# A change to a kernel

A Trainium2 kernel in raw Bass. Each change is traced through the code before it is run; then its result is given, and at the end why.

## The inputs

From the reference program:

~~~python
D_MODEL = 1024
BATCH = 1
SEQ = 512
DEPTH = 1
CHUNK = 64
D_MIX = D_MODEL
GM_GROUPS = 8
GM_GROUP_DIM = 64
GM_WIDTH = GM_GROUPS * GM_GROUP_DIM
GM_BLOCK = 128
DN_HEADS = 4
DN_HEAD_DIM = 128
DN_WIDTH = DN_HEADS * DN_HEAD_DIM
DN_CONV = 4
D_IN = 2 * GM_WIDTH + 4 * DN_WIDTH + 2 * DN_HEADS
D_FF = 2816
EPS = 1e-6
N_META = 16
BLOCK = 128
PAD = BLOCK - N_META
HEAD_DIM = 64
SB_HEADS = 8
SB_WIDTH = SB_HEADS * HEAD_DIM
SWA_Q_HEADS = 16
SWA_KV_HEADS = 2
SWA_GROUP = SWA_Q_HEADS // SWA_KV_HEADS
SWA_WIDTH = SWA_Q_HEADS * HEAD_DIM
SWA_KV_WIDTH = SWA_KV_HEADS * HEAD_DIM
WINDOW = 128
ROPE_THETA = 10000.0
RMS_EPS = 1e-6
SPLITS = (SB_WIDTH, SB_WIDTH, SB_WIDTH, SWA_WIDTH, SWA_KV_WIDTH, SWA_KV_WIDTH, SB_WIDTH, SWA_WIDTH, D_MODEL, D_MODEL)
IN_COLS = sum(SPLITS)
_drawn_inputs = setup_inputs
def setup_inputs(seed=0):
    out = dict(first_inputs(seed))
    for name, value in second_inputs(seed + 1).items():
        if name != "x":
            out[name + "_2"] = value
    return out
def setup_inputs(seed=0):
    import zlib
    import numpy as np
    out = dict(_drawn_inputs(seed))
    spreads = {}
    factors = {'gm_ln_g': 3.445,
     'gm_ln_b': 8.0,
     'dn_norm': 3.304,
     'ffn2_norm': 3.352,
     'norm_gain_2': 8.0,
     'attn_sinks_2': 8.0,
     'final_norm_gain_2': 2.702}
    for name, (base, spread) in spreads.items():
        noise = np.random.default_rng([zlib.crc32(name.encode()), seed]).standard_normal(out[name].shape)
        drawn = base * np.exp(spread * noise) if base else spread * noise
        out[name] = __import__('jax').numpy.asarray(drawn.astype(out[name].dtype))
    for name, factor in factors.items():
        out[name] = (out[name] * factor).astype(out[name].dtype)
    return out
~~~

## The kernel

This version passes the check below. Parts that the changes do not touch are left out, as marked.

~~~python
from contextlib import ExitStack
import numpy as np
import concourse.bass as bass
from concourse import mybir
P = 128
F32 = mybir.dt.float32
F32R = mybir.dt.float32r
ALU = mybir.AluOpType
ACT = mybir.ActivationFunctionType
AX_X = mybir.AxisListType.X
T = 512
D = 1024
KD = D // P
TT = T // P
FF = 2816
FP = FF // (2 * P)
SLAB = 2048
SC = SLAB // KD
META = 16
TM = META + T
CH = 64
NC = T // CH
H = 4
LEVELS = 6
GG = 8
HD = 64
# ... lines 27 to 31 left out
N_MIX = N_FFN1 + 3 * FP
# ... lines 33 to 39 left out
N_SLABS = N_OUT2 + 4
def constants():
    i, j = np.arange(P)[:, None], np.arange(P)[None, :]
    same = i // CH == j // CH
# ... lines 44 to 52 left out
    half = HD // 2
# ... lines 54 to 70 left out
def program(nc, a, out):
    with ExitStack() as ctx:
        sem = lambda name: ctx.enter_context(nc.semaphore(name))
        cursor = [(nc.sbuf_base + 31) // 32 * 32]
        def sb(name, shape, dt=F32):
            t = nc.alloc_sbuf_tensor_at(name, shape, dt, offset=cursor[0])
            cursor[0] += (4 * int(np.prod(shape[1:])) + 31) // 32 * 32
            return t
# ... lines 79 to 93 left out
        rtok = sb("rtok", [P, TT])
        sq = sb("sq", [P, 2, T])
        smalls_at = cursor[0]
        sumsq = sb("sumsq", [P, TM])
        gs = sb("gs", [P, 2, T])
        hf = sb("hf", [P, 2, T])
# ... lines 100 to 113 left out
        cumT, same, half0, half1 = (mixm[:, n] for n in range(4))
# ... lines 115 to 120 left out
        ya = sb("ya", [P, 4, T])
# ... lines 122 to 128 left out
        vb = sb("vb", [P, H, T])
# ... lines 130 to 141 left out
        S = sb("S", [P, 2, T])
        vtok_at = cursor[0]
        vtok = sb("vtok", [P, TT, T])
# ... lines 145 to 163 left out
        yh = lambda k: ya_hi[:, k] if k < 4 else yb_hi[:, k - 4]
# ... lines 165 to 167 left out
        s_e, s_beta, s_a, s_t, s_g, s_ea = (sm[:, n] for n in range(6))
# ... lines 169 to 175 left out
        Qs = sb("Qs", [P, 4, T])
        Ks = sb("Ks", [P, 4, TM])
        Vs = sb("Vs", [P, TT, T])
# ... lines 179 to 183 left out
        Vw = sb("Vw", [P, TT, P])
        Vwm = sb("Vwm", [META, P])
        attm = sb("attm", [P, 1408])
        scan_mask, neg_diag, win_mask, meta_mask = attm[:, 0:512], attm[:, 512:640], attm[:, 640:896], attm[:, 896:1408]
# ... lines 188 to 192 left out
        cosT, sinT = ropec[:, 5 * P:5 * P + TM], ropec[:, 5 * P + TM:]
        kraw = sb("kraw", [P, TM])
        cursor[0] = work_at
# ... lines 196 to 201 stand in the diff
        cursor[0] = region
        g_lowt = sb("g_lowt", [P, 12, T])
# ... lines 204 to 209 left out
        assert cursor[0] <= nc.sbuf_usable_end
# ... lines 211 to 213 left out
        ost = sb("ost", [P, TT, D])
        gain_row = sb("gain_row", [P, D])
        gt = lambda t: g_lowt[:, t] if t < 12 else g_hight[:, t - 12]
        banks = [ctx.enter_context(nc.psum_tensor(f"bank{i}", [P, 512], F32)) for i in range(8)]
# ... lines 218 to 223 left out
        x_loaded = [sem(f"x_loaded{t}") for t in range(TT)]
        consts, hvec_in, rows_in, row0_in = sem("consts"), sem("hvec_in"), sem("rows_in"), sem("row0_in")
        slab_loaded = [sem("slab_loaded0"), sem("slab_loaded1")]
        hi_done, split_done = sem("hi_done"), sem("split_done")
        eighths = sem("eighths")
        xT_mm, x_ready, cols_ready = sem("xT_mm"), sem("x_ready"), sem("cols_ready")
        sq_done, acc_done, stat_mm, ln_done, rstd_done = (
            sem(s) for s in ("sq_done", "acc_done", "stat_mm", "ln_done", "rstd_done"))
        xhi_done, xlo_done, gain_done = sem("xhi_done"), sem("xlo_done"), sem("gain_done")
        rt_mm, rt_done, r4_st, r4_ln, f_done = sem("rt_mm"), sem("rt_done"), sem("r4_st"), sem("r4_ln"), sem("f_done")
        meta_act, meta_dve, meta_mm, meta_loaded = sem("meta_act"), sem("meta_dve"), sem("meta_mm"), sem("meta_loaded")
        out_done = sem("out_done")
        f_gate, f_up, f_silu, f_mul, f_hi, f_lo = (sem(s) for s in ("f_gate", "f_up", "f_silu", "f_mul", "f_hi", "f_lo"))
        mix_in, lnc_in = sem("mix_in"), sem("lnc_in")
        rw_done, conv_step, conv_done, qkv_done = sem("rw_done"), sem("conv_step"), sem("conv_done"), sem("qkv_done")
        ba_split, ba_mm, act_sm, dve_sm, cum_mm = sem("ba_split"), sem("ba_mm"), sem("act_sm"), sem("dve_sm"), sem("cum_mm")
        ws_mm, ws_done = sem("ws_mm"), sem("ws_done")
        l2sq, l2mm, l2rn, l2n, va_done = sem("l2sq"), sem("l2mm"), sem("l2rn"), sem("l2n"), sem("va_done")
        r_mm, kq_mm, kt_mm, vt_mm = sem("r_mm"), sem("kq_mm"), sem("kt_mm"), sem("vt_mm")
        rs_done, er_done, exp_done = sem("rs_done"), sem("er_done"), sem("exp_done")
        arg_done, at_done, qd_done, l_done, tok_done, vb_done = (
            sem(s) for s in ("arg_done", "at_done", "qd_done", "l_done", "tok_done", "vb_done"))
        ln_st, ln_act, ln_app = sem("ln_st"), sem("ln_act"), sem("ln_app")
        m_done, t_init, z_mm0, pp_mm, pp_copy, zt_mm, z_sub, t_sub = (
            sem(s) for s in ("m_done", "t_init", "z_mm0", "pp_mm", "pp_copy", "zt_mm", "z_sub", "t_sub"))
        nw_mm, nw_done, sgu_mm, ya_done = sem("nw_mm"), sem("nw_done"), sem("sgu_mm"), sem("ya_done")
        fz_ev = sem("fz_ev")
        vn_mm, vn_done, su_mm, s_done, o_mm, f_ev, ya_mul = (
            sem(s) for s in ("vn_mm", "vn_done", "su_mm", "s_done", "o_mm", "f_ev", "ya_mul"))
        ob_done, ob_sq, ob_mm, ob_rn, ob_nrm, yb_done, y_hi, y_lo = (
            sem(s) for s in ("ob_done", "ob_sq", "ob_mm", "ob_rn", "ob_nrm", "yb_done", "y_hi", "y_lo"))
        att_in, kr_mm, kr_st, kr_done, rot_mm, rp_st, rope_done = (
            sem(s) for s in ("att_in", "kr_mm", "kr_st", "kr_done", "rot_mm", "rp_st", "rope_done"))
        zm_mm, am_st, gm_st, z_mm, a_st, d_st, g_done, w_done, x_mm, e_done, pv_mm = (
            sem(s) for s in ("zm_mm", "am_st", "gm_st", "z_mm", "a_st", "d_st", "g_done", "w_done", "x_mm", "e_done", "pv_mm"))
        tm_done, wm_done, xm_mm, em_done, pvm_mm, o1_done, f2_ev = (
            sem(s) for s in ("tm_done", "wm_done", "xm_mm", "em_done", "pvm_mm", "o1_done", "f2_ev"))
        zsilu, bz_done = sem("zsilu"), sem("bz_done")
        z2_mm, s_st, s2_done, p2_done, n_st, pn_done, x2_mm, e2_done, pv2_mm, o2_done = (
# ... lines 263 to 269 stand in the diff
            return banks[(4 if s < 2 else 0) + t][:, SC * (s % 2):SC * (s % 2) + SC]
        def gain(q, d):
# ... lines 272 to 277 left out
        vwf = gs[:].rearrange("p a b -> p (a b)")[:, 0:TM]
        w3 = lambda u: (gs[:, 0], gs[:, 1], hf[:, 0])[u % 3]
        block = ctx.enter_context(nc.Block())
        @block.sync
        def _(sp):
# ... lines 283 to 287 left out
            def ffn(n0, wg, wu, wd):
# ... lines 289 to 291 left out
                if n0:
                    load(n0, g[:, :, 0:SC])
                load(n0 + 1, u[:, :, 0:SC])
                with sp.Fori(1, FP) as i:
                    load(n0 + 2 * i, g[:, :, bass.ds(i * SC, SC)], n0 % 2)
                    load(n0 + 2 * i + 1, u[:, :, bass.ds(i * SC, SC)], (n0 + 1) % 2)
# ... lines 298 to 343 left out
            for t in range(TT):
                sp.wait_ge(ost_v, 2 * t + 2)
                sp.dma_start(ov[t], ost[:, t]).then_inc(out_done, 16)
            sp.wait_ge(out_done, 16 * TT)
        @block.gpsimd
        def _(pool):
            parts = pool.alloc_register("high_parts")
            def split(n, slot, loads):
                pool.wait_ge(slab_loaded[slot], 16 * loads)
                if not isinstance(n, int) or n >= 2:
                    pool.wait_ge(eighths, 8 * (n - 1))
                done = n + 1
                if not isinstance(n, int):
                    pool.reg_add(parts, parts, 1)
                    done = parts
                nc.gpsimd.tensor_scalar(w_hi[:, slot], raw[:, slot], 1.0, 0.0, ALU.mult, ALU.add).then_inc(hi_done, 1)
                pool.wait_ge(hi_done, done)
                nc.gpsimd.tensor_tensor(w_lo[:, slot], raw[:, slot], w_hi[:, slot].bitcast(F32), ALU.subtract).then_inc(split_done, 1)
            pool.wait_ge(split_done, 1)
            split(1, 1, 1)
            def slabs(n0, n1):
                pool.reg_mov(parts, n0)
# ... lines 366 to 375 stand in the diff
                if h >= 2:
                    pool.wait_ge(at_done, h - 1)
# ... lines 378 to 383 stand in the diff
            for t in range(TT):
                nc.gpsimd.tensor_scalar(vtok[:, t], vtok[:, t], mv[:, t, 0:1], rln[:, t:t + 1], ALU.subtract, ALU.mult).then_inc(ln_app, 1)
            for step, op in ((0, ALU.mult), (1, ALU.add)):
# ... lines 387 to 394 stand in the diff
            A = nc.scalar.activation
            def high(q, d):
                act.wait_ge(x_ready, 8 * q + d + 1)
                nc.scalar.mul(xn_hi[:, d, META:TM], xT[:, d], gain(q, d)).then_inc(xhi_done, 1)
            def square(q, d):
                if 8 * q + d >= 2:
                    act.wait_ge(acc_done, 8 * q + d - 1)
                A(sq[:, d % 2], xT[:, d], ACT.Square).then_inc(sq_done, 1)
            def root(q):
                act.preload_act_table_set("natural_log_exp_and_others")
                act.wait_ge(stat_mm, q + 1)
                A(rstd[:], banks[4][:], ACT.Ln, bias=epsc, scale=1.0 / D).then_inc(ln_done, 1)
                act.wait_ge(ln_done, q + 1)
                A(rstd[:], rstd[:], ACT.Exp, scale=-0.5).then_inc(rstd_done, 1)
# ... lines 409 to 413 left out
            def ffn(base):
                def pair(i, guard):
                    for f in range(2):
                        act.wait_ge(f_gate, base + 2 * i + f + 1)
                        A(gs[:, f], gs[:, f], ACT.Silu).then_inc(f_silu, 1)
                    for f in range(2):
                        act.wait_ge(f_mul, base + 2 * i + f + 1)
                        dst = h_hi[:, bass.ds(2 * i + f, 1), :] if guard else h_hi[:, f:f + 1, :]
                        nc.scalar.copy(dst.rearrange("p a t -> p (a t)"), hf[:, f]).then_inc(f_hi, 1)
                pair(0, False)
                if base == 0:
                    act.wait_ge(meta_dve, 2)
                    nc.scalar.copy(xn_hi[:, :, 0:META], meta_f[:]).then_inc(meta_act, 1)
# ... lines 427 to 457 left out
            for j in range(12):
                if j == 8:
# ... lines 460 to 463 left out
                    A(hp(s_e), ba[:, 0:4], ACT.Exp, scale=-1.0).then_inc(act_sm, 1)
                    act.wait_ge(dve_sm, 2)
                    A(s_t, s_a, ACT.Abs).then_inc(act_sm, 1)
                    act.wait_ge(act_sm, 2)
                    A(s_t, s_t, ACT.Exp, scale=-1.0).then_inc(act_sm, 1)
                    act.wait_ge(act_sm, 3)
                    A(s_t, s_t, ACT.Ln, bias=1.0).then_inc(act_sm, 1)
                    A(s_ea[:, 0:4], hvec[:, 1], ACT.Exp).then_inc(act_sm, 1)
                    act.wait_ge(dve_sm, 7)
                    A(s_eg, s_c[:, 0], ACT.Exp).then_inc(act_sm, 1)
                    act.wait_ge(dve_sm, 9)
                    A(s_kd, s_kd, ACT.Exp).then_inc(act_sm, 1)
                    A(egl[:], s_c[:, 2:4], ACT.Exp).then_inc(act_sm, 1)
                    def l2_root(i):
# ... lines 478 to 480 left out
                        A(gs[:, i % 2], banks[4 + i % 2][:], ACT.Ln, bias=epsc).then_inc(l2rn, 1)
                        act.wait_ge(l2rn, 2 * i + 1)
                        A(gs[:, i % 2], gs[:, i % 2], ACT.Exp, scale=-0.5).then_inc(l2rn, 1)
                    for i in range(9):
                        if i < 8:
                            act.wait_ge(qkv_done, i + 1)
                            if i >= 2:
                                act.wait_ge(l2mm, i - 1)
                            A(sq[:, i % 2], qkv[:, i], ACT.Square).then_inc(l2sq, 1)
                        if i:
                            l2_root(i - 1)
# ... lines 492 to 503 stand in the diff
                    act.wait_ge(arg_done, 2 * h)
                    act.wait_ge(er_done, h)
                else:
                    act.wait_ge(l2n, 8)
                nc.scalar.copy(gs[:, 0], banks[2][:]).then_inc(rs_done, 1)
# ... lines 509 to 511 left out
                A(gs[:, 1], gs[:, 0], ACT.Exp).then_inc(er_done, 1)
                for part, bias in ((0, s_ngc), (1, s_c[:, 0])):
                    act.wait_ge(arg_done, 2 * h + part + 1)
                    for p in range(4):
# ... lines 516 to 521 stand in the diff
                    A(rln[:], mv[:, :, 1], ACT.Ln, bias=epsc).then_inc(ln_act, 1)
                    act.wait_ge(ln_act, 1)
                    A(rln[:], rln[:], ACT.Exp, scale=-0.5).then_inc(ln_act, 1)
                for level in range(1, LEVELS):
                    for hh in range(2):
# ... lines 527 to 529 left out
                            act.wait_ge(zt_mm, n - 1)
                        nc.scalar.copy(Pp[:, hh], banks[hh][:]).then_inc(pp_copy, 1)
            for h in range(H):
# ... lines 533 to 545 stand in the diff
                    act.wait_ge(ob_done, h + 1)
                    if h >= 2:
                        act.wait_ge(ob_mm, h - 1)
                    A(sq[:, h % 2], vb[:, h], ACT.Square).then_inc(ob_sq, 1)
                if h:
# ... lines 551 to 554 left out
                    A(gs[:, e % 2], banks[4 + e % 2][:], ACT.Ln, bias=epsc, scale=1.0 / P).then_inc(ob_rn, 1)
                    act.wait_ge(ob_rn, 2 * e + 1)
                    A(gs[:, e % 2], gs[:, e % 2], ACT.Exp, scale=-0.5).then_inc(ob_rn, 1)
            for h in range(H):
                act.wait_ge(yb_done, h + 1)
                nc.scalar.copy(yh(4 + h), vb[:, h]).then_inc(y_hi, 1)
            norm(2)
            ffn(2 * FP)
            for d in range(KD):
                high(3, d)
                act.wait_ge(acc_done, 24 + 2 * d)
                A(sq[:, 0], xT[:, d], ACT.Square).then_inc(sq_done, 1)
                A(sq[:, 1], xT[:, d], ACT.Square, scale=cols[:, V_FIN1 + d:V_FIN1 + d + 1]).then_inc(sq_done, 1)
            root(3)
            act.wait_ge(r4_st, 2)
            A(gs[:, 1], gs[:, 1], ACT.Ln, bias=epsc, scale=1.0 / D).then_inc(r4_ln, 1)
            act.wait_ge(r4_ln, 1)
            A(gs[:, 1], gs[:, 1], ACT.Exp, scale=-0.5).then_inc(r4_ln, 1)
            act.wait_ge(rt_done, 2)
            for s in range(2):
                for t in range(TT):
                    if t % 2 == 0:
                        act.wait_ge(eighths, 8 * (N_P2 + 4 + s) + 2 * t + 4)
                    nc.scalar.mul(Vs[:, t, s * SC:(s + 1) * SC], banks[4 + t // 2][:, SC * (t % 2):SC * (t % 2) + SC], rtok[:, t:t + 1]).then_inc(pt_ev, 1)
                nc.scalar.copy(Vm[:, s * SC:(s + 1) * SC], banks[6][0:META, 0:SC]).then_inc(pt_ev, 1)
            act.wait_ge(vw_mm, 2)
# ... lines 581 to 594 stand in the diff
                    n = (u % 4 + 1) * P
                    act.wait_ge(z_mm, u + 1)
                    if u >= 2:
                        act.wait_ge(g_done, u - 1)
                    A(sq[:, u % 2, 0:n], banks[u % 2][:, 0:n], ACT.Abs).then_inc(a_st, 1)
                    act.wait_ge(a_st, 3 * u + 1)
                    A(sq[:, u % 2, 0:n], sq[:, u % 2, 0:n], ACT.Exp, scale=-1.0).then_inc(a_st, 1)
                    act.wait_ge(a_st, 3 * u + 2)
                    A(sq[:, u % 2, 0:n], sq[:, u % 2, 0:n], ACT.Ln, bias=1.0).then_inc(a_st, 1)
                u = step - 1
                if 0 <= u < 32:
                    n = (u % 4 + 1) * P
                    act.wait_ge(g_done, u + 1)
                    A(w3(u)[:, 0:n], w3(u)[:, 0:n], ACT.Exp).then_inc(w_done, 1)
                    if u % 4 == 3:
                        h = u // 4
                        act.wait_ge(tm_done, h + 1)
                        A(wm[:, h % 2], wm[:, h % 2], ACT.Exp).then_inc(wm_done, 1)
                u = step - 2
                if 0 <= u < 32:
# ... lines 615 to 618 left out
                    nc.scalar.copy(wT[:, u % 2, 0:n], banks[2 + u % 2][:, 0:n]).then_inc(e_done, 1)
                    if u % 4 == 3:
# ... lines 621 to 624 left out
                        nc.scalar.copy(wTm[:], banks[5][0:META, :]).then_inc(em_done, 1)
# ... lines 626 to 688 left out
        def _(dve):
# ... lines 690 to 717 left out
            def ffn(base, n0, q):
                def pair(i, guard):
# ... lines 720 to 858 left out
            for g in range(2):
                for hh in range(2):
# ... lines 861 to 866 left out
                    V.tensor_tensor(quarters(Tm[:, hh]), over4(ident), quarters(Mm[:, hh]), ALU.subtract).then_inc(t_init, 1)
                for hh in range(2):
                    h = 2 * g + hh
                    dve.wait_ge(z_mm0, h + 1)
                    V.tensor_tensor(quarters(Z[:, h]), over4(ident), quarters(banks[2 + hh][:]), ALU.subtract).then_inc(z_sub, 1)
                for level in range(LEVELS):
# ... lines 873 to 880 left out
                    for hh in range(2 if level else 0):
# ... lines 882 to 885 left out
                            dve.wait_ge(z_sub, g * 2 * LEVELS + hh + 1)
                        V.tensor_tensor(Z[:, h], Z[:, h], banks[2 + hh][:], ALU.subtract).then_inc(z_sub, 1)
# ... lines 888 to 894 stand in the diff
                        dve.wait_ge(ln_st, 4)
                        for t in range(TT):
                            V.bn_aggr(mv[:, t], st6[:, t]).then_inc(ln_st, 1)
            for m in range(4):
                dve.wait_ge(sgu_mm, m + 1)
                V.tensor_tensor(quarters(ya[:, m]), quarters(banks[m][:]), over4(bs[:, m]), ALU.add).then_inc(ya_done, 1)
            def ya_low(m):
                dve.wait_ge(y_hi, m + 1)
                V.tensor_tensor(yl(m), ya[:, m], yh(m).bitcast(F32), ALU.subtract).then_inc(y_lo, 1)
            for c in range(NC):
                r = slice(CH * (c % 2), CH * (c % 2) + CH)
                dve.wait_ge(vn_mm, c + 1)
                V.tensor_copy(vnew[r], banks[4][r]).then_inc(vn_done, 1)
                if c < NC - 1:
# ... lines 909 to 911 left out
                    else:
                        dve.wait_ge(s_done, c)
                        for h in range(H):
                            hc = slice(h * P, (h + 1) * P)
                            ins = V.scalar_tensor_tensor(out=S[:, (c + 1) % 2, hc], in0=S[:, c % 2, hc],
                                                         scalar=egl[:, c % 2, 4 * h + c // 2:4 * h + c // 2 + 1], in1=banks[5][:, hc],
                                                         op0=ALU.mult, op1=ALU.add)
                        ins.then_inc(s_done, 1)
                if 1 <= c <= 4:
                    dve.wait_ge(f_ev, c)
                    dve.wait_ge(ya_done, c)
# ... lines 923 to 936 stand in the diff
                                       op0=ALU.mult, op1=ALU.mult).then_inc(ob_nrm, 1)
                dve.wait_ge(ob_nrm, h + 1)
                dve.wait_ge(f_ev, 4 + h + 1)
                V.tensor_tensor(vb[:, h], vb[:, h], zT[:, h], ALU.mult).then_inc(yb_done, 1)
            for h in range(H):
                dve.wait_ge(y_hi, 4 + h + 1)
                dve.wait_ge(yb_done, h + 1)
                V.tensor_tensor(yl(4 + h), vb[:, h], yh(4 + h).bitcast(F32), ALU.subtract).then_inc(y_lo, 1)
            for m in range(KD + 1):
                if m < KD:
                    dve.wait_ge(eighths, 8 * N_OUT1 + 4 * m + 4)
                    V.tensor_tensor(xT[:, m], xT[:, m], banks[m % 4][:], ALU.add).then_inc(x_ready, 1)
# ... lines 949 to 952 left out
            V.tensor_tensor(gs[:, 1], banks[5][:], rstd[:], ALU.mult).then_inc(r4_st, 1)
            dve.wait_ge(r4_st, 1)
            V.tensor_tensor(gs[:, 1], gs[:, 1], rstd[:], ALU.mult).then_inc(r4_st, 1)
            V.memset(factor[:, 0:META], 1.0).then_inc(f_done, 1)
            dve.wait_ge(r4_ln, 2)
            V.tensor_tensor(factor_t, rstd[:], gs[:, 1], ALU.mult).then_inc(f_done, 1)
            dve.wait_ge(f_done, 2)
            for j in range(4):
                dve.wait_ge(eighths, 8 * N_P2 + 4 * j + 4)
                V.scalar_tensor_tensor(out=Qs[:, j], in0=banks[j][:], scalar=0.125, in1=factor_t, op0=ALU.mult, op1=ALU.mult).then_inc(pq_ev, 1)
                if j == 0:
                    token_factor(2)
            for j in range(6):
                dst = Ks[:, j] if j < 4 else kraw[:] if j == 4 else vwf
                dve.wait_ge(eighths, 8 * (N_P2 + 2) + 4 * j + 4 if j < 4 else 8 * (N_P2 + 6) + 4 * (j - 4) + 4)
# ... lines 968 to 976 left out
            def rope_k(g):
# ... lines 978 to 981 left out
                for half in range(2):
                    hc = slice(264 * half, 264 * half + 264)
                    V.tensor_tensor(hf[:, half, 0:264], banks[(5, 7)[half]][:, 0:264], sinT[:, hc], ALU.mult).then_inc(kr_st, 1)
                    V.tensor_tensor(Kw[:, g, hc], banks[2 + half][:, 0:264], cosT[:, hc], ALU.mult).then_inc(kr_st, 1)
                for half in range(2):
                    hc = slice(264 * half, 264 * half + 264)
                    dve.wait_ge(kr_st, 4 * g + 2 * half + 2)
                    V.tensor_tensor(Kw[:, g, hc], Kw[:, g, hc], hf[:, half, 0:264], ALU.add).then_inc(kr_done, 1)
            def q_ev(j):
                dve.wait_ge(eighths, 8 * (N_P2 + 7) + 4 * j + 4)
# ... lines 992 to 994 left out
                else:
                    dve.wait_ge(vw_mm, 2)
                V.scalar_tensor_tensor(out=gs[:, j % 2], in0=banks[j % 2][:], scalar=0.125, in1=factor_t, op0=ALU.mult, op1=ALU.mult).then_inc(pq_ev, 1)
            rope_k(0)
            q_ev(0)
            for j in range(8):
# ... lines 1001 to 1003 left out
                dve.wait_ge(pq_ev, 16 + j + 1)
# ... lines 1005 to 1008 left out
                V.tensor_tensor(hf[:, j % 2], banks[(6, 4)[j % 2]][:], sinT[:, META:], ALU.mult).then_inc(rp_st, 1)
                V.tensor_tensor(Qw[:, j], gs[:, j % 2], cosT[:, META:], ALU.mult).then_inc(rp_st, 1)
                dve.wait_ge(rp_st, 2 * j + 2)
                V.tensor_tensor(Qw[:, j], Qw[:, j], hf[:, j % 2], ALU.add).then_inc(rope_done, 1)
                if j == 0:
                    rope_k(1)
# ... lines 1015 to 1032 stand in the diff
                    bank = banks[u % 2]
                    dve.wait_ge(a_st, 3 * u + 3)
                    if u >= 1:
                        dve.wait_ge(d_st, 4 * u)
                    V.scalar_tensor_tensor(out=hf[:, 1, 0:n], in0=bank[:, 0:n], scalar=0.0, in1=sq[:, u % 2, 0:n], op0=ALU.max, op1=ALU.add).then_inc(d_st, 1)
# ... lines 1038 to 1041 left out
                    V.tensor_tensor_scan(w[:, ::-1], hf[:, 1, 0:n][:, ::-1], scan_mask[:, T - n:T][:, ::-1], 0.0, ALU.add, ALU.mult).then_inc(d_st, 1)
# ... lines 1043 to 1045 left out
                    V.tensor_tensor(w, bank[:, 0:n], w, ALU.subtract).then_inc(d_st, 1)
                    dve.wait_ge(d_st, 4 * u + 4)
                    V.tensor_tensor(w[:, n - P:n], w[:, n - P:n], neg_diag, ALU.add).then_inc(g_done, 1)
                    if u % 4 == 3:
# ... lines 1050 to 1056 stand in the diff
                if u >= 10 and u % 8 == 2:
                    j = (u - 10) // 8
                    dve.wait_ge(pvm_mm, 2 * j + 2)
                    V.tensor_copy(Qs[:, j], banks[4][:]).then_inc(o1_done, 1)
            V.tensor_scalar(tiny[:, 32:48], sinks[:], -1.0, None, ALU.mult).then_inc(s_st, 1)
            for j in range(4):
                dve.wait_ge(zsilu, j + 1)
                dve.wait_ge(o1_done, j + 1)
                V.tensor_tensor(zs[:, j], zs[:, j], Qs[:, j], ALU.mult).then_inc(bz_done, 1)
            for step in range(32 + 4):
                v = step
                if v < 32:
# ... lines 1069 to 1076 left out
                    elif v == 0:
                        dve.wait_ge(x_mm, 32)
                    V.tensor_tensor(s2, b2, win_mask[:, o:].unsqueeze(1).to_broadcast([P, 2, 256 - o]), ALU.add).then_inc(s_st, 1)
# ... lines 1080 to 1087 left out
                    V.tensor_tensor(tiny[:, c + 4:c + 6], tiny[:, c + 2:c + 4], tiny[:, 32 + 2 * j:34 + 2 * j], ALU.subtract).then_inc(s2_done, 1)
# ... lines 1089 to 1147 left out
        def _(pe):
# ... lines 1149 to 1184 left out
            def ffn(base, n0, q):
                def pair(i, first):
# ... lines 1187 to 1240 left out
            pe.wait_ge(x_loaded[TT - 1], 16)
            for d in range(KD - 1):
                turn(TT - 1, d, True)
            pe.wait_ge(cols_ready, 1)
            for t in range(TT):
                turn(t, KD - 1, t == TT - 1)
# ... lines 1247 to 1254 left out
            def lengths(i0):
                for i in range(i0, min(i0 + 2, 8)):
                    pe.wait_ge(l2sq, i + 1)
                    if i < 2:
                        pe.wait_ge(dve_sm, 7)
                    else:
                        pe.wait_ge(l2rn, 2 * i - 3)
                    mm1(banks[4 + i % 2][:], ones, sq[:, i % 2], start=True, stop=True).then_inc(l2mm, 1)
            for j in range(12):
                n, f = N_MIX + j // 2, j % 2
# ... lines 1265 to 1268 left out
                if j >= 4:
                    pe.wait_ge(rw_done, j - 3)
# ... lines 1271 to 1276 stand in the diff
                if j >= 9:
                    lengths(4 * j - 36)
# ... lines 1279 to 1287 left out
                if j == 3:
                    pe.wait_ge(ba_split, 4)
                    for k in range(KD):
                        c = slice(8 * k, 8 * k + P)
                        ins = three(banks[4][:], wba_hi[:, c], wba_lo[:, c], xn_hi[:, k, META:TM], xn_lo[:, k, META:TM], k == 0, k == KD - 1)
                    ins.then_inc(ba_mm, 1)
                if j == 6:
                    pe.wait_ge(dve_sm, 1)
# ... lines 1296 to 1306 stand in the diff
                    w = slice(k * SC, (k + 1) * SC)
                    o = bank[:, c0:c0 + SC]
                    mm1(o, xn_hi[:, k, c], w_hi[:, n % 2, w], start=k == 0, stop=False)
                    mm1(o, xn_hi[:, k, c], w_lo[:, n % 2, w], start=False, stop=False)
# ... lines 1311 to 1336 stand in the diff
                    ins = nc.tensor.transpose(banks[6][:, c], vT(h)[:, c], ident)
                ins.then_inc(vt_mm, 1)
                if h:
                    pe.wait_ge(l_done, h)
                for c in pair:
                    ins = mm1(banks[3][:, c], kT(h)[:, c], kT(h)[:, c], start=True, stop=True)
# ... lines 1343 to 1348 stand in the diff
                    pe.wait_ge(m_done, g * LEVELS * 2 + hh + 1)
                    if g:
                        pe.wait_ge(z_sub, 2 * LEVELS - 1 + hh)
                    for c in pair:
                        ins = nc.tensor.transpose(banks[2 + hh][:, c], Mm[:, hh, c], ident)
                    ins.then_inc(z_mm0, 1)
                for level in range(1, LEVELS):
                    last = level == LEVELS - 1
                    for hh in range(2):
# ... lines 1358 to 1363 left out
                        for c in pair:
                            ins = mm1(banks[hh][:, c], Mm[:, hh, c], Z[:, h, c], start=True, stop=True)
                        ins.then_inc(pp_mm, 1)
                    for hh in range(2):
# ... lines 1368 to 1372 left out
                        elif g:
# ... lines 1374 to 1377 left out
                        for c in pair:
# ... lines 1379 to 1515 left out
            def rotate_q(j):
                pe.wait_ge(pq_ev, 16 + j + 1)
# ... lines 1518 to 1521 left out
                mm1(banks[(6, 4)[j % 2]][:], rot_q, gs[:, j % 2], start=True, stop=True).then_inc(rot_mm, 1)
            pe.wait_ge(pq_ev, 16)
# ... lines 1524 to 1526 left out
            for j in range(8):
                if j >= 2:
                    pe.wait_ge(pq_ev, 16 + j - 1)
# ... lines 1530 to 1537 left out
            def gate_steps(count):
                for i in range(gate_at[0], gate_at[0] + count):
# ... lines 1540 to 1542 left out
                            pe.wait_ge(f2_ev, t - 1)
                        else:
                            pe.wait_ge(rope_done, 8)
# ... lines 1546 to 1558 stand in the diff
                    h, t = u // 4, u % 4
                    r, j, n = slice(HD * (h % 2), HD * (h % 2) + HD), h // 2, (t + 1) * P
                    if u >= 2:
                        pe.wait_ge(g_done, u - 1)
                    else:
                        pe.wait_ge(pq_ev, 24)
                    mm1(banks[u % 2][:, 0:n], Qs[r, j, t * P:(t + 1) * P], Ks[r, j, META:META + n], start=True, stop=True).then_inc(z_mm, 1)
                    gate_steps(1)
                u = step - 2
                if 0 <= u < 32:
# ... lines 1569 to 1575 left out
                    if t == 3:
# ... lines 1577 to 1579 left out
                        for b in range(TT):
                            ins = nc.tensor.transpose(banks[5][0:META, b * P:(b + 1) * P], wm[:, h % 2, b * META:(b + 1) * META], ident)
# ... lines 1582 to 1585 left out
                if 0 <= u < 32:
                    h, t = u // 4, u % 4
                    r, hc = slice(HD * (h % 2), HD * (h % 2) + HD), slice(HD * h, HD * h + HD)
# ... lines 1589 to 1718 left out
~~~

## The check

Each version is built for the chip and then run in the instruction-level simulator with its race detector on. The run must end, and the outputs must be finite and agree with the reference within bounds. A version can fail by a data race, a semaphore race, a deadlock, NaN or inf, wrong values, a read of memory that it has not written, or a refusal by the build. The simulator fills memory that was never written with NaN and refuses most reads of bytes that still belong to an earlier tile.

## Change 1, to the kernel above

~~~diff
--- before.py
+++ after.py
@@ -196,6 +196,7 @@
         wT = sb("wT", [P, 2, T])
         argm = sb("argm", [P, T])
         ctok = sb("ctok", [P, 32])
+        kblk = sb("kblk", [P, 4, 2 * META])
         wm = sb("wm", [P, 2, HD])
         wTm = sb("wTm", [META, T])
         assert cursor[0] <= nc.sbuf_usable_end
@@ -263,7 +264,7 @@
             sem(s) for s in ("z2_mm", "s_st", "s2_done", "p2_done", "n_st", "pn_done", "x2_mm", "e2_done", "pv2_mm", "o2_done"))
         a_hi, a_lo, sb_ev, sw_st, mg_done, mghi_done, mglo_done = (
             sem(s) for s in ("a_hi", "a_lo", "sb_ev", "sw_st", "mg_done", "mghi_done", "mglo_done"))
-        vw_mm = sem("vw_mm")
+        vw_mm, vg_done, kb_done = sem("vw_mm"), sem("vg_done"), sem("kb_done")
         pq_ev, pt_ev, th_done = sem("pq_ev"), sem("pt_ev"), sem("th_done")
         fsq_done, fsum_done, fln_done, ost_v = sem("fsq_done"), sem("fsum_done"), sem("fln_done"), sem("ost_v")
         def out_bank(s, t):
@@ -366,10 +367,10 @@
                 with pool.Fori(n0 // 2, n1 // 2) as i:
                     split(2 * i, 0, i + 1)
                     split(2 * i + 1, 1, i + 1)
-            last_before = N_MIX + 9
-            assert N_SLABS % 2 and last_before % 2 == 0
-            slabs(2, last_before)
-            split(last_before, 0, last_before // 2 + 1)
+            n = N_MIX + 7
+            assert N_SLABS % 2 and n % 2 == 0
+            slabs(2, n)
+            split(n, 0, n // 2 + 1)
             for h in range(H):
                 e = (sq, hf)[h % 2]
                 pool.wait_ge(rs_done, h + 1)
@@ -378,6 +379,9 @@
                     pool.wait_ge(l_done, h - 1)
                 nc.gpsimd.tensor_tensor(quarters(e[:, 0]), quarters(gs[:, 0]), over4(neg_incl), ALU.add).then_inc(arg_done, 1)
                 nc.gpsimd.tensor_tensor(quarters(e[:, 1]), over4(neg_strict), quarters(gs[:, 0]), ALU.subtract).then_inc(arg_done, 1)
+                if h == 1:
+                    split(n + 1, 1, n // 2 + 1)
+            split(n + 2, 0, n // 2 + 2)
             pool.wait_ge(ln_act, 2)
             pool.wait_ge(ln_st, 8)
             pool.wait_ge(lnc_in, 32)
@@ -387,8 +391,8 @@
                 for t in range(TT):
                     pool.wait_ge(ln_app, 4 * step + t + 1)
                     nc.gpsimd.tensor_tensor(vtok[:, t], vtok[:, t], lnc[:, step], op).then_inc(ln_app, 1)
-            split(last_before + 1, 1, last_before // 2 + 1)
-            slabs(last_before + 2, N_SLABS - 1)
+            split(n + 3, 1, n // 2 + 2)
+            slabs(n + 4, N_SLABS - 1)
             split(N_SLABS - 1, 0, N_SLABS // 2 + 1)
         @block.scalar
         def _(act):
@@ -492,12 +496,12 @@
                     act.preload_act_table(ACT.Silu)
                 act.wait_ge(conv_done, j + 1)
                 A(qkv[:, j], hf[:, j % 2], ACT.Silu).then_inc(qkv_done, 1)
-            for b in range(4):
-                act.wait_ge(eighths, 8 * (N_MIX + 6) + 4 * b + 4)
-                for t in range(2 * (b % 2), 2 * (b % 2) + 2):
-                    A(vtok[:, t, (b // 2) * SC:(b // 2 + 1) * SC], banks[(6, 7, 0, 1)[b]][:, (t % 2) * SC:(t % 2 + 1) * SC],
-                      ACT.Gelu_apprx_tanh, scale=rtok[:, t:t + 1]).then_inc(va_done, 1)
             act.preload_act_table_set("natural_log_exp_and_others")
+            def gate_ev(j):
+                t = j % 4
+                act.wait_ge(eighths, 8 * (N_MIX + 6) + 4 * (j // 2) + 4)
+                nc.scalar.mul(vtok[:, t, (j // 4) * SC:(j // 4 + 1) * SC], banks[(7, 0, 1, 7)[j // 2]][:, (j % 2) * SC:(j % 2 + 1) * SC],
+                              rtok[:, t:t + 1]).then_inc(va_done, 1)
             for h in range(H):
                 act.wait_ge(r_mm, h + 1)
                 if h:
@@ -516,6 +520,11 @@
                         e = (sq, hf)[h % 2][:, part, p * P:(p + 1) * P]
                         A(e, e, ACT.Exp,
                           bias=bias[:, 4 * h + p:4 * h + p + 1]).then_inc(exp_done, 1)
+                for j in ((0, 1), (2, 3), (), (4, 5, 6, 7))[h]:
+                    gate_ev(j)
+            act.wait_ge(va_done, 8)
+            for t in range(TT):
+                A(vtok[:, t], vtok[:, t], ACT.Gelu_apprx_tanh).then_inc(vg_done, 1)
             for g in range(2):
                 if g:
                     act.wait_ge(ln_st, 8)
@@ -533,13 +542,14 @@
                 act.wait_ge(nw_mm, h + 1)
                 nc.scalar.mul(kb[:, h], banks[6 + h % 2][:], -1.0).then_inc(nw_done, 1)
             for c in range(NC):
+                if c >= 4:
+                    act.wait_ge(ya_mul, 4)
+                    nc.scalar.copy(yh(c - 4), ya[:, c - 4]).then_inc(y_hi, 1)
                 act.wait_ge(fz_ev, c + 1)
                 if c < 4:
                     A(gs[:, c % 2], gs[:, c % 2], ACT.Gelu_apprx_tanh).then_inc(f_ev, 1)
                 else:
                     A(zT[:, c - 4], zT[:, c - 4], ACT.Silu).then_inc(f_ev, 1)
-                    act.wait_ge(ya_mul, 4)
-                    nc.scalar.copy(yh(c - 4), ya[:, c - 4]).then_inc(y_hi, 1)
             act.preload_act_table_set("natural_log_exp_and_others")
             for h in range(H + 1):
                 if h < H:
@@ -581,14 +591,13 @@
             nc.scalar.copy(Vw[:].rearrange("p a b -> p (a b)"), banks[4][:]).then_inc(pt_ev, 1)
             nc.scalar.copy(Vwm[:], banks[6][0:META, 0:P]).then_inc(pt_ev, 1)
             act.preload_act_table_set("natural_log_exp_and_others")
-            for half in range(2):
-                act.wait_ge(zm_mm, half + 1)
-                A(sq[:, 0, 256 * half:256 * half + 256], banks[2 + half][:, 0:256], ACT.Abs).then_inc(am_st, 1)
+            act.wait_ge(zm_mm, 1)
+            A(sq[:, 0], banks[2][:], ACT.Abs).then_inc(am_st, 1)
+            act.wait_ge(am_st, 1)
+            A(sq[:, 0], sq[:, 0], ACT.Exp, scale=-1.0).then_inc(am_st, 1)
             act.wait_ge(am_st, 2)
-            A(sq[:, 0], sq[:, 0], ACT.Exp, scale=-1.0).then_inc(am_st, 1)
-            act.wait_ge(am_st, 3)
             A(sq[:, 0], sq[:, 0], ACT.Ln, bias=1.0).then_inc(am_st, 1)
-            act.wait_ge(gm_st, 2)
+            act.wait_ge(gm_st, 1)
             for step in range(32 + 3):
                 u = step
                 if u < 32:
@@ -888,7 +897,7 @@
                         if level < LEVELS - 1:
                             V.tensor_tensor(Tm[:, hh], Tm[:, hh], banks[4 + hh][:], ALU.subtract).then_inc(t_sub, 1)
                     if g == 0 and level in (2, 3):
-                        dve.wait_ge(va_done, 8)
+                        dve.wait_ge(vg_done, TT)
                         for t in range(2 * level - 4, 2 * level - 2):
                             V.bn_stats(st6[:, t], vtok[:, t]).then_inc(ln_st, 1)
                     if g == 0 and level == 4:
@@ -923,14 +932,15 @@
                     V.tensor_tensor(ya[:, c - 1], ya[:, c - 1], gs[:, (c - 1) % 2], ALU.mult).then_inc(ya_mul, 1)
                 if c > 4:
                     ya_low(c - 5)
+                if c == NC - 1:
+                    ya_low(3)
+                    dve.wait_ge(o_mm, NC)
+                    for h in range(H):
+                        V.tensor_copy(vb[:, h], banks[h][:]).then_inc(ob_done, 1)
                 dve.wait_ge(eighths, 8 * (N_MIX + 8) + 4 * c + 4)
                 if 2 <= c < 4:
                     dve.wait_ge(ya_mul, c - 1)
                 V.tensor_tensor(gs[:, c % 2] if c < 4 else zT[:, c - 4], banks[6 + c % 2][:], rstd[:], ALU.mult).then_inc(fz_ev, 1)
-            dve.wait_ge(o_mm, NC)
-            for h in range(H):
-                V.tensor_copy(vb[:, h], banks[h][:]).then_inc(ob_done, 1)
-            ya_low(3)
             for h in range(H):
                 dve.wait_ge(ob_rn, 2 * h + 2)
                 V.scalar_tensor_tensor(out=vb[:, h], in0=vb[:, h], scalar=cols[:, V_DN:V_DN + 1], in1=gs[:, h % 2],
@@ -1015,18 +1025,20 @@
             def gate_ev(t):
                 dve.wait_ge(eighths, 8 * (N_P2 + 11) + 4 * t + 4)
                 V.tensor_tensor(zs[:, t] if t < 12 else gt(t - 12), banks[6 + t % 2][:], factor_t, ALU.mult).then_inc(f2_ev, 1)
-            dve.wait_ge(am_st, 4)
+            V.memset(kblk[:], 0.0).then_inc(kb_done, 1)
+            dve.wait_ge(kb_done, 1)
+            dve.wait_ge(pq_ev, 12)
+            for half in range(2):
+                r = slice(HD * half, HD * half + HD)
+                V.tensor_copy(kblk[r, :, META * half:META * half + META], Ks[r, :, 0:META]).then_inc(kb_done, 1)
+            dve.wait_ge(am_st, 3)
             dve.wait_ge(rope_done, 8)
-            for half in range(2):
-                c = slice(256 * half, 256 * half + 256)
-                V.scalar_tensor_tensor(out=hf[:, 0, c], in0=banks[2 + half][:, 0:256], scalar=0.0, in1=sq[:, 0, c], op0=ALU.max, op1=ALU.add).then_inc(gm_st, 1)
+            V.scalar_tensor_tensor(out=hf[:, 0], in0=banks[2][:], scalar=0.0, in1=sq[:, 0], op0=ALU.max, op1=ALU.add).then_inc(gm_st, 1)
+            dve.wait_ge(gm_st, 1)
+            V.tensor_tensor_scan(gs[:, 0, ::-1], meta_mask[:, ::-1], hf[:, 0, ::-1], 0.0, ALU.mult, ALU.add).then_inc(gm_st, 1)
             dve.wait_ge(gm_st, 2)
-            V.tensor_tensor_scan(gs[:, 0, ::-1], meta_mask[:, ::-1], hf[:, 0, ::-1], 0.0, ALU.mult, ALU.add).then_inc(gm_st, 1)
+            V.tensor_tensor(argm[:], banks[2][:], gs[:, 0], ALU.subtract).then_inc(gm_st, 1)
             dve.wait_ge(gm_st, 3)
-            for half in range(2):
-                c = slice(256 * half, 256 * half + 256)
-                V.tensor_tensor(argm[:, c], banks[2 + half][:, 0:256], gs[:, 0, c], ALU.subtract).then_inc(gm_st, 1)
-            dve.wait_ge(gm_st, 5)
             for u in range(32 + 4):
                 if u < 32:
                     n = (u % 4 + 1) * P
@@ -1050,7 +1062,7 @@
                         h = u // 4
                         if h >= 2:
                             dve.wait_ge(xm_mm, h - 1)
-                        V.tensor_tensor(wm[:, h % 2].rearrange("p (a b) -> p a b", a=4), argm[:, 256 * (h % 2) + 64 * (h // 2):256 * (h % 2) + 64 * (h // 2) + 64].rearrange("p (a b) -> p a b", a=4),
+                        V.tensor_tensor(wm[:, h % 2].rearrange("p (a b) -> p a b", a=4), argm[:].rearrange("p (j t h m) -> p j h t m", j=4, t=4, h=2)[:, h // 2, h % 2],
                                         ctok[:, 4 * h:4 * h + 4].unsqueeze(2).to_broadcast([P, 4, META]), ALU.subtract).then_inc(tm_done, 1)
                 if u < 32 and (3 * u + 3) // 8 > 3 * u // 8:
                     gate_ev(3 * u // 8)
@@ -1271,6 +1283,11 @@
                 else:
                     pe.wait_ge(x_ready, 8 + 5 + j)
                 feature_steps(n, f, 0, 4, banks[j % 4])
+                if j == 9:
+                    pe.wait_ge(dve_sm, 6)
+                    for i, w in enumerate((cumT, same, half0, half1)):
+                        ins = mm1(banks[5][:, 16 * i:16 * i + 16], w, s_g, start=True, stop=True)
+                    ins.then_inc(cum_mm, 1)
                 if j >= 10:
                     lengths(4 * j - 38)
                 feature_steps(n, f, 4, KD, banks[j % 4])
@@ -1296,11 +1313,6 @@
                     for t in range(TT):
                         ins = nc.tensor.transpose(banks[5][:, 8 * t:8 * t + 8], baf[:, t * P:(t + 1) * P], ident[0:8, 0:8])
                     ins.then_inc(ba_mm, 1)
-                if j == 8:
-                    pe.wait_ge(dve_sm, 6)
-                    for n, w in enumerate((cumT, same, half0, half1)):
-                        ins = mm1(banks[5][:, 16 * n:16 * n + 16], w, s_g, start=True, stop=True)
-                    ins.then_inc(cum_mm, 1)
             def token_tile(n, t, bank, c0):
                 c = slice(META + t * P, META + (t + 1) * P)
                 for k in range(KD):
@@ -1311,26 +1323,32 @@
                     ins = mm1(o, xn_lo[:, k, c], w_hi[:, n % 2, w], start=False, stop=k == KD - 1)
                     if k % 4 == 3:
                         ins.then_inc(eighths, 1)
-            for j in range(8):
+            def gate_tile(j):
                 n, t = N_MIX + 6 + j // 4, j % 4
                 if t == 0:
                     pe.wait_ge(split_done, n + 1)
-                    pe.wait_ge(ws_done, 2) if j == 0 else pe.wait_ge(rw_done, 12)
-                token_tile(n, t, banks[(6, 7, 0, 1)[j // 2]], SC * (j % 2))
+                if j == 0:
+                    pe.wait_ge(ws_done, 2)
+                elif j == 6:
+                    pe.wait_ge(va_done, 2)
+                token_tile(n, t, banks[(7, 0, 1, 7)[j // 2]], SC * (j % 2))
+            pair = [slice(p * P, (p + 1) * P) for p in range(4)]
+            gate_tile(0)
+            gate_tile(1)
             pe.wait_ge(l2n, 8)
-            pe.wait_ge(va_done, 4)
+            pe.wait_ge(rw_done, 12)
             for h in range(H):
                 if h:
                     pe.wait_ge(rs_done, h)
                 for p in range(4):
                     ins = mm1(banks[2][:, p * P:(p + 1) * P], s_g[:, 4 * h + p:4 * h + p + 1].to_broadcast([P, P]), cumT, start=True, stop=True)
                 ins.then_inc(r_mm, 1)
-                pair = [slice(p * P, (p + 1) * P) for p in range(4)]
                 if h:
                     pe.wait_ge(tok_done, 2 * h)
                 for c in pair:
                     ins = nc.tensor.transpose(banks[5][:, c], kT(h)[:, c], ident)
                 ins.then_inc(kt_mm, 1)
+                pe.wait_ge(qkv_done, 8 + h + 1)
                 if h:
                     pe.wait_ge(vb_done, h)
                 for c in pair:
@@ -1343,6 +1361,9 @@
                 for c in pair:
                     ins = mm1(banks[4][:, c], kT(h)[:, c], qT(h)[:, c], start=True, stop=True)
                 ins.then_inc(kq_mm, 1)
+                for j in ((2, 3), (4,), (5,), (6, 7))[h]:
+                    gate_tile(j)
+            pe.wait_ge(va_done, 8)
             for g in range(2):
                 for hh in range(2):
                     h = 2 * g + hh
@@ -1546,13 +1567,11 @@
                     feature_steps(N_P2 + 11 + t // 2, t % 2, k, k + 1, banks[6 + t % 2])
                 gate_at[0] += count
             pe.wait_ge(kr_done, 4)
+            pe.wait_ge(kb_done, 3)
             for i in range(4 * TT):
-                j, t, c = i // TT, i % TT, i * META
-                for half in range(2):
-                    r = slice(HD * half, HD * half + HD)
-                    ins = mm1(banks[2 + half][:, c:c + META], Qs[r, j, t * P:(t + 1) * P], Ks[r, j, 0:META], start=True, stop=True)
-                    if i == 4 * TT - 1:
-                        ins.then_inc(zm_mm, 1)
+                j, t, c = i // TT, i % TT, i * 2 * META
+                ins = mm1(banks[2][:, c:c + 2 * META], Qs[:, j, t * P:(t + 1) * P], kblk[:, j], start=True, stop=True)
+            ins.then_inc(zm_mm, 1)
             for step in range(32 + 3):
                 u = step
                 if u < 32:
~~~

### Trace

1. Hunks in order.
- a. New SBUF tensor `kblk` [P, 4, 32].
- b. New semaphores `vg_done`, `kb_done`.
- c. Pool: `n = N_MIX + 7`; splits n, n+1 (after h == 1), n+2 (after the h loop), n+3, then `slabs(n + 4, ...)`.
- d. ACT: the Gelu evacuation of banks (6,7,0,1) becomes `gate_ev(j)`, a mul from banks (7,0,1,7) inside the h loop, then an in-place Gelu on `vtok` that increments `vg_done`.
- e. ACT: the `yh(c - 4)` copy moves ahead of the `fz_ev` wait.
- f. ACT: one Abs over `banks[2]`; `am_st` ends at 3; `gm_st` wait 2 becomes 1.
- g. DVE: `bn_stats` waits for `vg_done`.
- h. DVE: `ya_low(3)` and the `vb` copies move into trip c == 7.
- i. DVE: memset and two copies fill `kblk`; the meta chain reads `banks[2]` only.
- j. DVE: the `argm` operand becomes a rearrange indexed `[:, h // 2, h % 2]`.
- k. PE: the cum matmuls move from j == 8 to j == 9.
- l. PE: `gate_tile(j)` interleaved in the h loop; new waits on `rw_done`, `qkv_done`, `va_done`.
- m. PE: 16 matmuls of `Qs[:, j]` with `kblk[:, j]` into `banks[2]`.

2. Hunk c, parity. The passing code asserts `(N_MIX + 9) % 2 == 0`, so N_MIX is odd. The new assert is `n % 2 == 0` with n = N_MIX + 7, which is even as well. It holds. With M = N_MIX, `split(n, 0, n//2+1)`, `split(n+1, 1, n//2+1)`, `split(n+2, 0, n//2+2)`, `split(n+3, 1, n//2+2)` follow the pattern slab 2i to slot 0 and 2i+1 to slot 1, both with i+1 loads. Slab n+3 = M+10 is the old `last_before + 1`, and n+4 the old `last_before + 2`.

3. Hunk c against hunk l: is there a cycle? `gate_tile(4)` in PE trip h=1 waits for `split_done >= M+8`, met by split(M+7), which precedes the pool h loop and needs `eighths >= 8*(M+6)`, the end of the j loop. Split(M+8) after pool h=1 needs `8*(M+7)`: tiles 0 to 3, two increments each, and tiles 2 and 3 end PE trip h=0. Split(M+9) needs `8*(M+8)`, after tile 7 in PE h=3, which depends on pool trips up to h=2 or 3, all ahead of that split. The sp load waits are left out. No cycle in the printed lines.

4. Hunk d, `eighths` counts. Base B = 8*(M+6). Tiles 0,1 give B+4, tiles 2,3 B+8, tile 5 B+12, tile 7 B+16. `gate_ev(j)` waits for B + 4*(j//2) + 4: j=0,1 need B+4 (bank 7), j=2,3 B+8 (bank 0), j=4,5 B+12 (bank 1), j=6,7 B+16 (bank 7). Each bank is read only after both halves are written. Bank 7 is rewritten by tile 6 behind `pe.wait_ge(va_done, 2)`. Banks 0 and 1 are first written after `rw_done >= 12`. Later reuse of banks 0, 1 sits behind `pe.wait_ge(va_done, 8)`. ACT h=3 needs tiles 6,7, which PE issues without needing ACT's later work.

5. Hunk d, removed waits. The old `pe.wait_ge(va_done, 4)` implied all twelve `qkv` Silus, since ACT issued them earlier; `qkv_done >= 8+h+1` now covers the `vT(h)` transpose. The Gelu waits for `va_done >= 8`, and `bn_stats` waits for `vg_done >= 4`. The pool normalisation waits for `ln_st >= 8`, which follows `bn_stats`. The Ln on `rln` now follows a Gelu with no explicit preload; the Trainium skill, "ScalarE: Activation LUTs", says the back end places a load before each activation needing one.

6. Hunks e and h. ACT c=4 waits for `ya_mul >= 4`, which DVE issues in c=4 after `f_ev >= 4` from ACT c=3. `ya_low(3)` in DVE c=7 needs `y_hi >= 4`, the ACT c=7 copy, which follows ACT c=6 (`fz_ev >= 7`, DVE c=6) and now precedes the `fz_ev >= 8` wait. `o_mm >= 8` ahead of the last `fz_ev`: the PE lines are left out.

7. Hunk k. At j=9 the cum matmuls wait for `dve_sm >= 6` and precede `lengths(0)`, which waits for `dve_sm >= 7`; the order cum, then lengths, is unchanged. `lengths(0)` writes bank 5 at i=1 behind `dve_sm >= 7`. Renaming the loop variable to `i` keeps `n` intact for the second `feature_steps`.

8. Hunks f, i, m: counts. `kb_done`: memset 1, copies 2 and 3; PE waits for 3. `zm_mm` reaches 1. `am_st` 1, 2, 3 matches the DVE wait. `gm_st`: ACT waits for 1, the only reader of `sq[:, 0]`; DVE waits 1, 2, 3. The copies keep both operands on the same partitions, 0 to 63 or 64 to 127. The `Ks` evacuation counts (lines 968 to 976) are left out. `kblk` takes 512 bytes after `ctok` in the `work_at` area; its earlier occupants are left out, and the memset has no wait of its own. The last earlier DVE wait is `rp_st >= 16`. Whether an alias is still read there is not decidable from the printed lines.

9. Hunk m, layout. i = 4j + t, c = 32i, so column = 128j + 32t + 16·half + m: `kblk[r, :, 16*half:...]` is nonzero only on that half's rows. i=0 fills columns 0 to 31, i=15 fills 480 to 511. This is order (j t h m). The scan with `meta_mask` still meets groups of 16 columns; whether the mask repeats every 16 is left out.

10. Hunk j, the read. The rearrange output is `p j h t m`, shape [128, 4, 2, 4, 16]. Does the index pick the right head? `[:, h // 2, h % 2]` selects j = h//2 and the h axis = h%2, leaving [128, 4 (t), 16]. For h=3: offset 128 + 16 = 144, t step 32, columns 144, 176, 208, 240, which step 9 gives to j=1, half=1. For h=7: 400 up to 511, in range. The shape matches the output `[P, 4, 16]` and the `ctok` broadcast. The old read, `256*(h%2) + 64*(h//2)`, chose the same head.

11. Hunk m, operands. The matmul now reads all 128 rows of `Qs[:, j]`, all written by the `Qs[:, j]` evacuations, so the zero blocks multiply finite values. Sixteen `start=True` matmuls in one bank clear bits only; the Trainium skill, "PSUM — Partial Sum Buffer", states data outside the output stays. ACT's Abs and DVE's reads of bank 2 are ordered by `am_st >= 3`. `mm1` is left out, so any operand dtype demand on `kblk` is unseen; it is declared like `Ks`.

12. Weighing. Every printed count, bank reuse and index closes. The riskiest new accesses are tile 6's rewrite of bank 7, closed by `pe.wait_ge(va_done, 2)`, and the `kblk` memset in an aliased area. The forecast is a pass.

Verdict before the run: it passes the check (chance of passing: 62 in 100).

### Result

The version passed the check.

## Why change 1 passed

A near version failed with a data race:

~~~text
PsumBankConflict: PSUM bank conflict (core 0): Activation READ(bank1) and the earlier PE WRITE(bank1) both use PSUM bank 1, partitions 0-31, and nothing orders them: the earlier instruction is PE instruction #2172 and engine Activation is only synchronized with PE instructions through #2132.
Prior Instruction I-5559 :  PE Matmult out=[dt.float32@bank1_set+256:[[512, 128], [1, 256]]] in=[dt.float32r@w_hi_50_set+1792:[[4096, 128], [1, 256]], dt.float32r@xn_lo_54_set+3840:[[4224, 128], [1, 128]]] start_tensor_calc=False stop_tensor_calc=True tile_size=(128, 128) tile_position=(0, 0)  update:S[eighths]++1
[cut]
~~~

From that version to this one:

~~~diff
--- before.py
+++ after.py
@@ -500,5 +500,5 @@
             def gate_ev(j):
                 t = j % 4
-                act.wait_ge(eighths, 8 * (N_MIX + 6) + 2 * j + 2)
+                act.wait_ge(eighths, 8 * (N_MIX + 6) + 4 * (j // 2) + 4)
                 nc.scalar.mul(vtok[:, t, (j // 4) * SC:(j // 4 + 1) * SC], banks[(7, 0, 1, 7)[j // 2]][:, (j % 2) * SC:(j % 2 + 1) * SC],
                               rtok[:, t:t + 1]).then_inc(va_done, 1)
@@ -521,5 +521,5 @@
                         A(e, e, ACT.Exp,
                           bias=bias[:, 4 * h + p:4 * h + p + 1]).then_inc(exp_done, 1)
-                for j in ((0, 1), (2, 3), (4,), (5, 6, 7))[h]:
+                for j in ((0, 1), (2, 3), (), (4, 5, 6, 7))[h]:
                     gate_ev(j)
             act.wait_ge(va_done, 8)
~~~

The likeliest break was `gate_ev`, where two token tiles share one PSUM bank. The rule comes from the Trainium skill, "PSUM — Partial Sum Buffer": two engines on one bank and quadrant collide even at different columns. The message agrees.

With B = `8 * (N_MIX + 6)` and two `eighths` increments per tile, tile j ends at B + 2j + 2. The near version waited only for that count.

The PE write in the message is the last matmul of `gate_tile(5)`: `bank1_set+256`, weight offset 1792 = 7·256, and 3840 = 7·528 + 16 + 128, so k = 7 and t = 1. The reader is cut from the message. It is likely `gate_ev(4)` in trip h = 2, which reads columns 0 to 255 at B + 10, while tile 5 ends at B + 12. The gap from #2132 to #2172 is 40, likely 16 instructions after `r_mm` plus 24 tile matmuls.

There, `gate_ev(0)` and `gate_ev(2)` were covered by `act.wait_ge(r_mm, h + 1)`, which follows tiles 1 and 3.

The passing wait `4 * (j // 2) + 4` gives B + 12 for j = 4, 5 and B + 16 for j = 6, 7. It also closes `gate_ev(6)` against tile 7 on bank 7, which was open at B + 14 (not run). The simulator pass settles nothing about the chip.

The trace in hindsight. Step 4 decided it: B+4, B+8, B+12 and B+16 recount correctly, and it shows each bank read only after both halves are written. Step 12 ranked tile 6's rewrite of bank 7 and the `kblk` memset as riskiest, while the near version broke at the `eighths` wait that step 4 closed.

Steps 3 (sp load waits), 6 (`o_mm`), 8 (`Ks` counts, the `kblk` alias), 9 (`meta_mask` period) and 11 (`mm1`) rested on left-out lines. The pass settles these for the build and the simulator: no deadlock, no reported race on `kblk`, values within bounds.

To carry over. When PE fills one PSUM bank as two column halves and another engine evacuates them, check that each read waits for the count of the bank's last write, not only that of its own half, or that PE waits for that read before it writes the bank again. Run this for every trip, because an unrelated wait such as `r_mm` can cover some trips and miss others.
